# A change to a kernel

A Trainium2 kernel in raw Bass. Each change is traced through the code before it is run; then its result is given, and at the end why.

## The inputs

From the reference program:

~~~python
D_MODEL = 1024
BATCH = 1
SEQ = 256
DEPTH = 1
HEAD_DIM = 64
QBLOCK = 128
EPS = 1e-5
SWA_HEADS = 8
SWA_KV_HEADS = 2
SWA_WINDOW = 128
DIFF_HEADS = 4
NSA_HEADS = 8
NSA_KV_HEADS = 2
CMP_BLOCK = 32
CMP_STRIDE = 16
CMP_HIDDEN = 256
SEL_BLOCK = 64
SEL_TOPN = 16
SEL_QCHUNK = 32
NSA_WINDOW = 512
BRANCH_WIDTH = 512
N_BRANCHES = 3
N_EXPERTS = 32
TOP_K = 4
D_EXPERT = D_MODEL
SWIGLU_LIMIT = 7.0
SWIGLU_ALPHA = 1.702
MOE_BLOCK = 128
A_Q = SWA_HEADS * HEAD_DIM
A_KV = SWA_KV_HEADS * HEAD_DIM
B_QK = DIFF_HEADS * 2 * HEAD_DIM
B_V = DIFF_HEADS * 2 * HEAD_DIM
C_Q = NSA_HEADS * HEAD_DIM
C_KV = NSA_KV_HEADS * HEAD_DIM
NSA_GATES = NSA_HEADS * 3
MERGE_GATES = N_BRANCHES * D_MODEL
IN_SPLITS = (A_Q, A_KV, A_KV, B_QK, B_QK, B_V, C_Q, C_KV, C_KV, C_KV, C_KV, C_KV, C_KV, NSA_GATES, MERGE_GATES)
IN_WIDTH = sum(IN_SPLITS)
DEPTH_2 = 2
GRID_W = 64
CTX_LEN = 256
N_MOD = 9
D_FF = 2816
NA_HEADS = 8
NA_HEAD_DIM = 64
NA_WIDTH = NA_HEADS * NA_HEAD_DIM
NA_KH = 8
NA_KW = 16
def setup_inputs(seed=0):
    out = dict(first_inputs(seed))
    for name, value in second_inputs(seed + 1).items():
        if name != "x":
            out[name + "_2"] = value
    return out
def setup_inputs(seed=0):
    import zlib
    import numpy as np
    out = dict(_drawn_inputs(seed))
    spreads = {}
    factors = {'b_in': 3.574,
     'sinks': 7.095,
     'diff_lambda': 5.343,
     'cmp_pos': 5.94,
     'cmp_b1': 8.0,
     'cmp_b2': 8.0,
     'router_b': 3.652,
     'exp_b1': 8.0,
     'exp_b2': 8.0,
     'mod_b_2': 3.183,
     'norm_g_2': 3.962,
     'na_rpb_2': 8.0,
     'final_g_2': 2.865}
    for name, (base, spread) in spreads.items():
        noise = np.random.default_rng([zlib.crc32(name.encode()), seed]).standard_normal(out[name].shape)
        drawn = base * np.exp(spread * noise) if base else spread * noise
        out[name] = jnp.asarray(drawn.astype(out[name].dtype))
    for name, factor in factors.items():
        out[name] = (out[name] * factor).astype(out[name].dtype)
    return out
~~~

## The kernel

This version passes the check below. Parts that the changes do not touch are left out, as marked.

~~~python
from contextlib import ExitStack
import numpy as np
import concourse.bass as bass
from concourse import mybir
ALU = mybir.AluOpType
ACT = mybir.ActivationFunctionType
F32 = mybir.dt.float32
F32R = mybir.dt.float32r
BF16 = mybir.dt.bfloat16
I32 = mybir.dt.int32
AX_X = mybir.AxisListType.X
P = 128
D = 1024
T = 256
DC = D // P
TB = T // P
EPS1, EPS2 = 1e-5, 1e-6
HD = 64
N_EXPERTS, TOP_K = 32, 4
LIMIT, ALPHA = 7.0, 1.702
NCMP = (T - 32) // 16 + 1
LAM_INIT = 0.8 - 0.6 * 1.0
NEG = -1e30
FF = 2816
FC = FF // P
N_MOD = 9
GRID_W, ROWS = 64, T // 64
KW = 16
Z_QA, Z_QC, Z_QB, Z_KB, Z_KA, Z_VA, Z_VB, Z_KCM, Z_VCM, Z_KSL, Z_VSL, Z_KWN, Z_VWN, Z_GATE, Z_MERGE = (
# ... lines 30 to 37 stand in the diff
FFNS = [(0, 0), (0, 1), (1, 0), (2, 0), (3, 0)]
CAP = 64
# ... lines 40 to 50 left out
VEC_AT = {}
# ... lines 52 to 58 left out
CONST_AT = {}
# ... lines 60 to 64 left out
ATT = [(kind, blk, g) for kind in ("swa", "slc", "win", "diff") for blk in range(TB) for g in range(2)]
NA_STEPS = [(blk, pair) for blk in range(TB) for pair in range(4)]
MODS = [(1, 0, g, 1) for g in range(6)] + [(2, layer, g, 2 if (layer, g) < (0, 5) else 1)
# ... lines 68 to 74 stand in the diff
             "gather0", "gather1", "down1", "result", "resultb")
MOE_PLACES = (0, 1, 2, 3, 0, 1, 2, 3, 0, 1, 2, 3, 2, 1)
MU = {name: n for n, name in enumerate(MOE_UNITS)}
TURN_UNITS, TURN_SLOTS, TURN_SIGNALS = len(MOE_UNITS), len(MOE_SLOTS), 18
# ... lines 79 to 81 left out
MOE_RELEASE = [("units", MU[("gate0", "up0", "gate1", "up1", "down0", "down1")[j // 4]] + 1) if j % 4 == 3
               else ("slots", j // 4 * 3 + j % 4 + 1) for j in range(TURN_SLOTS)]
def mod_unit(n):
    return f"mod{n}"
def mods_ending(lo, hi):
    return [6 + s // 4 for s in range(lo, hi) if s % 4 == 3]
class Plan:
    def __init__(self):
        self.units, self.n_units = {}, 0
        self.slots, self.stream = {}, []
        self.released = {}
        self.n_slot_signals = 0
# ... lines 94 to 100 stand in the diff
        while len(self.place) < len(self.stream):
            s = len(self.place)
# ... lines 103 to 108 left out
    def unit(self, name, n=1):
        self.units[name] = self.n_units
        self.n_units += n
    def load(self, name, sources):
        self.slots[name] = len(self.stream)
        self.stream += sources
    def gemm(self, name, tensor, index, k_chunks, col0, cols, n_units, mods_every=0, mods_end=0, split=False):
        self.unit(name, n_units)
        self.slots[name] = []
        before = self.n_mod_slots
        for k in range(0, k_chunks, 2):
            self.slots[name].append(len(self.stream))
            if k + 2 < k_chunks:
                self.n_slot_signals += 1
                self.released[len(self.stream)] = ("slots", self.n_slot_signals)
            else:
                self.released[len(self.stream)] = ("units", self.n_units)
            if split:
                self.split_no[len(self.stream)] = len(self.split_at)
                self.split_at.append(len(self.stream))
            self.stream.append((tensor, index, k, 2, col0, cols))
            self.since_mods += 1
            if self.n_mod_slots < 4 * mods_end and self.since_mods >= mods_every:
                self.mod_slots(1)
                self.since_mods = 0
# ... lines 134 to 139 stand in the diff
            self.mod_at.append(len(self.stream))
            self.n_mod_slots += 1
            self.released[len(self.stream)] = ("mods", self.n_mod_slots)
            k = 2 * ((self.n_mod_slots - 1) % 4)
            self.stream.append(("mod_w" if block_ == 1 else "mod_w_2", layer, k, 2, g * D, D))
# ... lines 145 to 176 stand in the diff
    p.unit("norm1")
    p.unit("h_turn", 2)
# ... lines 179 to 183 left out
    while p.n_units % 4 != 2:
        p.pads.append(f"pad{len(p.pads)}")
# ... lines 186 to 192 stand in the diff
    p.n_units += TURN_UNITS * TURNS
    p.stream += [None] * (TURN_SLOTS * TURNS)
    p.n_slot_signals += TURN_SIGNALS * TURNS
    for j in range(TURN_SLOTS):
        kind, n = MOE_RELEASE[j]
# ... lines 198 to 201 left out
    p.n_units = p.moe_unit + 4 * max(PLACE_USES) * TURNS
    p.unit("norm2")
    p.unit("norm3")
    for e, (f, _) in enumerate(FFNS):
        if e >= 2:
            p.unit(f"norm{(7, 8, 10)[e - 2]}")
            p.since_mods = -2
# ... lines 209 to 218 stand in the diff
            p.gemm("even_vu", "even_w_in", 0, DC, D, D, 2, split=True)
            p.unit("norm6")
# ... lines 221 to 241 left out
    at, holder, buffers, earlier = 0, [None] * MOD_SUMS, [], []
# ... lines 243 to 245 left out
        earlier.append([holder[b] for b in mine])
# ... lines 247 to 251 left out
PLAN = make_plan()
U = PLAN.units
# ... lines 254 to 261 left out
        self.eng, self.sem, self.n, self.per_turn, self.turn, self.first = eng, sem, 0, 0, None, 0
# ... lines 263 to 267 left out
    def link(self, ins):
        self.done(ins)
        self.settle()
    def enter(self, turn, per_turn):
        self.turn, self.per_turn, self.first = turn, per_turn, self.n
    def leave(self, turns):
        assert self.n - self.first == self.per_turn, (self.n - self.first, self.per_turn)
        self.n, self.turn = self.first + turns * self.per_turn, None
def build(nc, ins, out):
    with ExitStack() as ctx:
# ... lines 278 to 280 left out
        def sem(name):
            if name not in sems:
                sems[name] = ctx.enter_context(nc.semaphore(name))
            return sems[name]
# ... lines 285 to 287 left out
        ring = sb("ring", [P, RING, SLOT])
        vecs = sb("vecs", [P, VEC_COLS])
        consts = sb("consts", [P, CONST_COLS])
        xT = sb("xT", [P, DC, T])
        hT_at = -(-nc.sbuf_base // 32) * 32
        hT = sb("hT", [P, DC, T])
        rstd = sb("rstd", [P, 2, T])
        cs = sb("cs", [P, DC])
        cs2 = sb("cs2", [P, DC, 2])
        mod1 = sb("mod1", [P, 6, DC])
# ... lines 298 to 300 left out
        small = sb("small", [P, 704])
# ... lines 302 to 306 left out
        def vec(name, *dims):
            at, width = VEC_AT[name]
            v = vecs[:, at:at + width]
            return v
# ... lines 311 to 313 left out
        ident, ones, before = const("ident"), const("ones"), const("before")
        def area(at, *dims):
            n = int(np.prod(dims))
            assert at + n <= ARENA, (at, n)
            v = arena[:, at:at + n]
            if len(dims) == 2:
                v = v.rearrange("p (a b) -> p a b", a=dims[0])
            if len(dims) == 3:
                v = v.rearrange("p (a b c) -> p a b c", a=dims[0], b=dims[1])
            return v
        zT = area(0, 29, T)
        vnat = area(7424, TB, 7 * P)
        alibi_full = area(9216, 1024).bitcast(BF16).rearrange("p (h k) -> p h k", h=8)
        alibi_near = area(10240, 1024).bitcast(BF16).rearrange("p (h k) -> p h k", h=8)
        o_nat = area(13312, TB, 3, 512)
        probs = area(16384, 2, 1024)
        probsT = area(18432, 1024)
# ... lines 331 to 337 stand in the diff
        cT = area(0, DC, T)
        acc = area(2048, DC, T)
        moe = {}
        at = 4096
# ... lines 342 to 382 left out
        psum_full = sem("psum_full")
        psum_free = [sem(f"psum_free{i}") for i in range(4)]
        dve_steps = sem("dve_steps")
        def unit(u):
            return psum[:, u % 4, :]
        def open_unit(pe, u, turn=None, per_turn=0, free=None):
            n = u // 4
            if turn is not None:
                pe.wait_ge((free or psum_free)[u % 4], turn * (per_turn // 4) + n)
            elif n:
                pe.wait_ge((free or psum_free)[u % 4], n)
        def await_unit(eng, u, turn=None, per_turn=0, full=None):
            eng.wait_ge(full or psum_full, u + 1 if turn is None else turn * per_turn + (u + 1))
        def await_freed(eng, u, turn=None, per_turn=0, free=None):
            n = u // 4 + 1
            eng.wait_ge((free or psum_free)[u % 4], n if turn is None else turn * (per_turn // 4) + n)
        def await_slot(pe, s):
            pe.wait_ge(landed[PLAN.place[s]], 16 * PLAN.landing[s])
        def await_release(eng, s):
            kind, n = PLAN.released[s]
            eng.wait_ge({"slots": slots_used, "units": psum_full, "mods": sem("mod_slots_used")}[kind], n)
        def slot_ap(s, rows=2, cols=D):
            return ring[:, PLAN.place[s], 0:rows * cols].rearrange("p (k n) -> p k n", k=rows)
# ... lines 406 to 431 left out
            def unit(self, name):
                return psum[:, MOE_PLACES[MU[name]], :]
            def await_unit(self, eng, name):
                eng.wait_ge(self.full, self.full_base + (MU[name] + 1))
            def await_freed(self, eng, name):
                place = MOE_PLACES[MU[name]]
                eng.wait_ge(self.free[place], self.free_base[place] + (USE_NO[MU[name]] + 1))
            def open_unit(self, eng, name):
                place = MOE_PLACES[MU[name]]
                eng.wait_ge(self.free[place], self.free_base[place] + USE_NO[MU[name]])
# ... lines 442 to 449 left out
            def await_slot(self, eng, j):
                place = PLAN.place[PLAN.moe_slot + j]
                times = j // RING2 + 1 if self.x else PLAN.landing[PLAN.moe_slot + j]
                eng.wait_ge((landed_x if self.x else landed)[place],
                            self.turn * (16 * TURN_SLOTS // RING2) + 16 * times)
# ... lines 455 to 463 left out
        def load_pair(sp, c, before_turn=None):
            for j, (name, e, k, half) in enumerate(MOE_SLOTS):
                if j < RING2 and before_turn:
                    before_turn(j)
                else:
                    c.await_used(sp, j - RING2)
                src = ins[name][c.experts[e]].rearrange("(k p) n -> p k n", p=P)[:, k:k + 2, half * D:(half + 1) * D]
                place = PLAN.place[PLAN.moe_slot + j]
                sp.dma_start(slot_ap(PLAN.moe_slot + j), src).then_inc((landed_x if c.x else landed)[place], 16)
# ... lines 473 to 481 left out
        landed_x = [sem(f"slot_landed_x{i}") for i in range(RING2)]
# ... lines 483 to 489 left out
        def _(sp):
            def stream(s0, s1):
                for s in range(s0, s1):
                    if PLAN.before[s] is not None:
# ... lines 494 to 499 stand in the diff
                    await_release(sp, PLAN.before[PLAN.moe_slot + j])
            load_pair(sp, first_turn(0), before_first)
# ... lines 502 to 504 left out
            with sp.If(many(sp) > CAP):
                sp.wait_ge(psum_full, PLAN.after_moe)
                rounds_loop(sp, None, lambda c, last=False: load_pair(sp, c))
                sp.wait_ge(full_x, TURN_UNITS + ROUND_UNITS * (ROUNDS - 1))
            stream(moe_end, len(PLAN.stream))
            sp.wait_ge(sem("h_ready"), len(PLAIN_NORMS))
            sp.dma_start(out.rearrange("(k p) t -> p k t", p=P), hT[:, :, :]).then_inc(sem("stored"), 16)
            sp.wait_ge(sem("stored"), 16)
        @block.gpsimd
        def _(pool):
# ... lines 515 to 517 left out
            pool.tensor_tensor(view, view, mask, ALU.add).then_inc(sem("rpb_masked"), 1)
# ... lines 519 to 521 left out
        @block.scalar
# ... lines 523 to 537 stand in the diff
                    if half is not None:
                        await_freed(act, U[NORM_AFTER[n]] + half)
                    act.activation(squares[:, chunks_, :], src[:, chunks_, :], ACT.Square).then_inc(
                        sem("squares_ready"), 1)
                await_freed(act, U[f"norm{n}"])
# ... lines 543 to 554 stand in the diff
            for m in range(2):
                for f in range(2):
                    last = act.activation(hidden[:, m, f, 0:2 * NCMP],
# ... lines 558 to 571 stand in the diff
                u = U[f"scores{s}"]
                act.wait_ge(sem("row_max_ready"), s + 1)
                for j in range(4):
                    src = unit(u)[:, j * T:j * T + kw]
                    last = act.activation(probs[:, s % 2, j * T:j * T + kw], src, ACT.Exp,
                                          bias=stats[:, 1, s, j:j + 1], accum_out=stats[:, 2, s, j:j + 1])
                last.then_inc(psum_free[u % 4], 1)
                if kind == "swa":
                    act.activation(stats[:, 3, s, :], stats[:, 3, s, :], ACT.Exp).then_inc(sem("sink_exp"), 1)
            def turned(s):
                kind, blk, g = ATT[s]
                u = U[f"turn{s}"]
                n = 4 * (blk + 1) * P
                await_unit(act, u)
# ... lines 586 to 594 stand in the diff
                u = U["branch_turn"] + b
# ... lines 596 to 610 stand in the diff
            norm(1, xT[:, :, :], hT[:, :, :])
# ... lines 612 to 616 left out
            for b in range(TB):
                act.wait_ge(sem("top_ready"), b + 1)
                act.activation(route[:, 128 + 32 * b:160 + 32 * b], route[:, 36 * b:36 * b + 32], ACT.Exp,
                               bias=route[:, 88 + b:89 + b]).then_inc(sem("route_exp"), 1)
            u = U["gate_turn"]
            await_unit(act, u)
            act.activation(gateT[0:N_EXPERTS, :], unit(u)[0:N_EXPERTS, 0:T], ACT.Copy).then_inc(psum_free[u % 4], 1)
# ... lines 624 to 631 left out
            def high(c, *slots):
                for j in slots:
                    c.await_used(act, j - HIGHS)
                    c.await_slot(act, j)
                    act.activation(high_ap(j, D), slot_ap(PLAN.moe_slot + j), ACT.Copy).then_inc(
                        sem("expert_high_ready" + c.x), 1)
            def experts(c, last=False):
# ... lines 639 to 646 left out
                def swish(e):
                    act.wait_ge(sem("gate_clamped" + c.x), c.turn * 2 + (e + 1))
                    act.activation(moe_buf("glu"), moe_buf("gate"), ACT.Silu, scale=ALPHA).then_inc(
# ... lines 650 to 734 left out
            act.wait_ge(sem("h_ready"), 3)
# ... lines 736 to 805 left out
        def _(pe):
            def gemm(name, k_chunks, n_chunks, operands, parts_ready=None):
                slots, u0 = PLAN.slots[name], U[name]
                n_units = sum(-(-n // 4) for _, _, n in operands)
                for u in range(n_units):
                    open_unit(pe, u0 + u)
                for k in range(k_chunks):
                    s = slots[k // 2]
                    if parts_ready and k % 2 == 0:
                        parts_ready(k)
                    if k % 2 == 0:
                        await_slot(pe, s)
                    w = slot_ap(s, 2, n_chunks * P)
                    u = u0
                    for rhs, c0, n in operands:
                        for j in range(n):
                            mm = pe.matmul(unit(u + j // 4)[:, (j % 4) * T:(j % 4 + 1) * T],
                                           w[:, k % 2, (c0 + j) * P:(c0 + j + 1) * P], rhs(k),
                                           start=(k == 0 and j % 2 == 0), stop=(k == k_chunks - 1),
                                           skip_group_check=True)
                            if k == k_chunks - 1 and (j % 4 == 3 or j == n - 1):
                                mm.then_inc(psum_full, 1)
                        u += -(-n // 4)
                    if k % 2 == 1 and k != k_chunks - 1:
                        mm.then_inc(slots_used, 1)
            def split_gemm(name, k_chunks, n_chunks, high, low, parts_ready=None, halves_last=False):
# ... lines 832 to 849 left out
                def await_parts(k):
                    if k % 2 == 0:
                        pe.wait_ge(sem("w_split"), PLAN.split_no[slots[k // 2]] + 1)
# ... lines 853 to 868 left out
            def mod_sum(n):
                conds = MODS[n][3]
                u = U[mod_unit(n)]
                pe.wait_ge(sem("mod_partials"), n + 1)
                open_unit(pe, u)
                for c in range(conds):
                    for j in range(DC):
                        at = j * conds + c
                        mm = pe.matmul(unit(u)[:, at:at + 1], mod_sums[:, MOD_BUFFERS[n][c], j * P:(j + 1) * P],
                                       ones[:, 0:1], start=True, stop=True)
                mm.then_inc(psum_full, 1)
            def mod_sums_of(name):
                for n in PLAN.mods_after[name]:
                    mod_sum(n)
            def norm(n, squares):
                u = U[f"norm{n}"]
                open_unit(pe, u)
                for k in range(DC):
                    if k == 0 or (k == 4 and n in NORM_AFTER):
                        pe.wait_ge(sem("squares_ready"), squares_before(n) + k // 4 + 1)
                    mm = pe.matmul(unit(u)[:, 0:T], ones, squares[:, k, :], start=(k == 0), stop=(k == DC - 1))
                mm.then_inc(psum_full, 1)
# ... lines 891 to 902 stand in the diff
                u = U["vnat"] + b
                open_unit(pe, u)
# ... lines 905 to 910 stand in the diff
            for m in range(2):
                for half in range(2):
                    await_slot(pe, PLAN.slots["cmp_w1"] + 2 * m + half)
# ... lines 914 to 918 left out
                                       blocks[:, m, j * 32:j * 32 + 31], start=(j == 0), stop=(j == 15))
# ... lines 920 to 925 stand in the diff
            for f in range(2):
                pe.matmul(unit(u)[:, 0:2 * NCMP], w2[:, 0, f, :], hidden[:, 0, f, 0:2 * NCMP],
                          start=(f == 0), stop=(f == 1))
            for g in range(2):
                for f in range(2):
                    mm = pe.matmul(unit(u)[0:NCMP, 512 + g * HD:512 + (g + 1) * HD],
                                   hidden[:, 1, f, g * NCMP:(g + 1) * NCMP], w2[:, 1, f, 0:HD],
# ... lines 933 to 938 stand in the diff
            for b in range(TB):
                for g in range(2):
                    rows = slice(64 * g, 64 * g + 64)
                    for j in range(4):
                        at = 512 * g + (b * 4 + j) * 16
# ... lines 944 to 949 stand in the diff
                open_unit(pe, u)
# ... lines 951 to 966 stand in the diff
                rows = slice(64 * g, 64 * g + 64)
                open_unit(pe, u)
                for j in range(4):
                    qz, kz = {"swa": (Z_QA + j, Z_KA), "slc": (Z_QC + j, Z_KSL), "win": (Z_QC + j, Z_KWN),
                              "diff": (Z_QB + j, Z_KB + j)}[kind]
# ... lines 972 to 978 stand in the diff
                await_freed(pe, U[f"scores{s}"])
                open_unit(pe, u)
                for j in range(4):
                    for kb in range(nb):
# ... lines 983 to 989 stand in the diff
                for j in range(4):
                    col = {"swa": HD * g, "slc": 5 * P + HD * g, "win": 6 * P + HD * g, "diff": P * (1 + j)}[kind]
                    for kb in range(nb):
                        mm = pe.matmul(unit(u)[:, j * dv:(j + 1) * dv], probsT[:, (j * nb + kb) * P:(j * nb + kb + 1) * P],
# ... lines 994 to 1003 stand in the diff
            for br in range(3):
                u = U["branch_turn"] + br
                open_unit(pe, u)
                for c in range(4):
                    for b in range(TB):
                        mm = pe.transpose(unit(u)[:, c * T + b * P:c * T + (b + 1) * P],
# ... lines 1010 to 1017 stand in the diff
            pe.wait_ge(sem("merged_ready"), 1)
# ... lines 1019 to 1021 left out
            pe.wait_ge(sem("h_ready"), 2)
            for b in range(TB):
# ... lines 1024 to 1027 left out
                mm.then_inc(psum_full, 1)
# ... lines 1029 to 1035 left out
            mm.then_inc(psum_full, 1)
# ... lines 1037 to 1045 left out
            pe.matmul(unit(u)[:, 2 * E:3 * E], ones, mask[:, E:2 * E], start=False, stop=True).then_inc(psum_full, 1)
# ... lines 1047 to 1051 left out
            mm.then_inc(psum_full, 1)
# ... lines 1053 to 1239 left out
            for s in range(len(NA_STEPS)):
# ... lines 1241 to 1259 left out
                mm.then_inc(psum_full, 1)
# ... lines 1261 to 1267 left out
            mm.then_inc(psum_full, 1)
# ... lines 1269 to 1283 left out
        def _(dve):
# ... lines 1285 to 1290 left out
            def free(ins_, u):
                ins_.then_inc(psum_free[u % 4], 1)
            def finish(ins_, u, done):
                free(ins_, u)
# ... lines 1295 to 1308 stand in the diff
                block_, layer, g, conds = MODS[n]
                s = PLAN.mod_at[i]
                await_slot(dve, s)
                w = slot_ap(s)
                for c in range(conds):
                    last_group = MOD_BUFFER_BEFORE[n][c]
                    if pair == 0 and last_group is not None:
                        await_unit(dve, U[mod_unit(last_group)])
# ... lines 1317 to 1332 left out
            def modulation(n):
# ... lines 1334 to 1345 left out
                at = (layer * N_MOD + g) * DC
                free(dve.tensor_tensor(m, unit(u)[:, 0:conds * DC].rearrange("p (k s) -> p k s", s=conds),
                                       wide(vec("mod_b2")[:, at:at + DC], conds), ALU.add), u)
                if g % 3 == 1:
                    await_freed(dve, u)
                    at = (layer * 3 + g // 3) * DC
                    link(dve.scalar_tensor_tensor(m, m, 1.0, wide(vec("norm_g2")[:, at:at + DC], conds), ALU.add,
                                                  ALU.mult))
# ... lines 1354 to 1369 stand in the diff
                                           rstd[:, 0:1, :].broadcast_to([P, n_chunks, T]), ALU.mult))
                    for k in range(first, first + n_chunks):
# ... lines 1372 to 1377 left out
                def low_part(part):
                    two = slice(2 * part, 2 * part + 2)
                    dve.wait_ge(sem("h_high_ready"), H_PARTS * (n - 3) + part + 1)
                    dve.tensor_tensor(h_low[:, two, :], dst[:, two, :], h_high[:, two, :].bitcast(F32),
                                      ALU.subtract).then_inc(sem("h_parts"), 1)
                if n in PLAIN_NORMS:
                    scaled(0, DC).then_inc(sem("h_ready"), 1)
                    return
                for part in range(H_PARTS):
                    scaled(2 * part, 2).then_inc(sem("h_whole"), 1)
# ... lines 1388 to 1394 stand in the diff
                for half in range(-(-nc_ // 4)):
# ... lines 1396 to 1398 left out
                    last = dve.tensor_tensor(zT[:, z:z + k, :], chunks(u, k), wide(vec("b_in")[:, z:z + k], T), ALU.add)
# ... lines 1400 to 1403 left out
            for m, z in enumerate((Z_KCM, Z_VCM)):
                dst = blocks[:, m, :].rearrange("p (j c) -> p j c", j=16)
                for g in range(2):
                    for odd in range(2):
                        for late in range(2):
                            src = zT[64 * g:64 * g + 64, z, 16 * late:16 * late + 16 * NCMP]
                            src = src.rearrange("p (c x) -> p x c", x=16)[:, odd::2, :]
# ... lines 1411 to 1416 left out
            dve.tensor_tensor(small[:, 192:196], unit(u)[:, 30:128:32], vec("cmp_b1"), ALU.add).then_inc(
# ... lines 1418 to 1426 left out
            for b in range(TB):
                cb = const("cmp_bias")[:, None, 16 * b:16 * b + NCMP].broadcast_to([P, 4, NCMP])
                for g in range(2):
                    src = unit(u)[:, 512 * g + 64 * b:512 * g + 64 * b + 64]
                    src = src.rearrange("p (h c) -> p h c", h=4)[:, :, 0:NCMP]
# ... lines 1432 to 1437 left out
            dve.tensor_tensor(cp, cp, wide(small[:, 360:376], NCMP), ALU.subtract).then_inc(sem("cmp_shifted"), 1)
# ... lines 1439 to 1442 left out
            for b in range(TB):
                cv = const("cmp_valid")[:, None, 16 * b:16 * b + NCMP].broadcast_to([P, 8, NCMP])
# ... lines 1445 to 1450 stand in the diff
                await_freed(dve, U["vnat"] + b)
                gates = small[:, 24 * b:24 * b + 24].rearrange("p (h r) -> p h r", h=8)
                last = dve.tensor_tensor(o_nat[:, b, 2, :].rearrange("p (h d) -> p h d", h=8),
# ... lines 1454 to 1459 stand in the diff
                kw = P * (blk + 1)
# ... lines 1461 to 1474 left out
            def attended(s):
                kind, blk, g = ATT[s]
                u = U[f"out{s}"]
                await_freed(dve, U[f"scores{s}"])
                if kind == "swa":
                    dve.wait_ge(sem("sink_exp"), [a[0] for a in ATT[:s + 1]].count("swa"))
# ... lines 1481 to 1517 left out
            dve.tensor_scalar(small[:, 400:408], small[:, 400:408], 1.0 / P, EPS1, ALU.mult, ALU.add).then_inc(
# ... lines 1519 to 1524 left out
                last = dve.tensor_tensor(ob, ob, vec("subln")[:, None, :].broadcast_to([P, 4, P]), ALU.mult)
            last.then_inc(sem("branches_ready"), 1)
            def mods_of(name):
                for i, s in enumerate(PLAN.mod_at):
                    if PLAN.slots[name][0] < s <= PLAN.slots[name][-1] + 1:
                        mod_slot(i)
# ... lines 1531 to 1543 stand in the diff
                        await_freed(dve, u)
# ... lines 1545 to 1775 left out
            dve.wait_ge(sem("h_ready"), 3)
# ... lines 1777 to 1893 left out
        at = np.cumsum([512, 128, 128, 512, 512, 512, 512, 128, 128, 128, 128, 128, 128, 24])
        qa, ka, va, qb, kb, vb, qc, kcm, vcm, ksl, vsl, kwn, vwn, gates, merge = np.split(w, at, axis=1)
# ... lines 1896 to 1900 left out
    vec = {
        "c": cols(a["c"]), "mod_b": cols(a["mod_b"]), "norm1": cols(a["norm1_g"]), "norm2": cols(a["norm2_g"]),
        "b_in": cols(mixer_columns(a["b_in"])), "final1": cols(a["final_g"]),
        "exp_b1": cols(a["exp_b1"]),
        "cmp_pos": cols(a["cmp_pos"]), "cmp_b1": cols(a["cmp_b1"]),
        "cmp_b2k": np.concatenate([a["cmp_b2"][0, 0]] * 2)[:, None], "cmp_b2v": rows(a["cmp_b2"][0, 1]),
# ... lines 1907 to 1931 left out
    ins = {}
    for name, v in arrays.items():
        arrays[name] = v = np.ascontiguousarray(v)
        ins[name] = nc.dram_tensor(f"in_{name}", v.shape, mybir.dt.from_np(v.dtype), kind="ExternalInput").ap()
# ... lines 1936 to 1939 left out
~~~

## The check

Each version is built for the chip and then run in the instruction-level simulator with its race detector on. The run must end, and the outputs must be finite and agree with the reference within bounds. A version can fail by a data race, a semaphore race, a deadlock, NaN or inf, wrong values, a read of memory that it has not written, or a refusal by the build. The simulator fills memory that was never written with NaN and refuses most reads of bytes that still belong to an earlier tile.

## Change 1, to the kernel above

~~~diff
--- before.py
+++ after.py
@@ -30,8 +30,9 @@
     0, 4, 8, 12, 16, 17, 18, 22, 23, 24, 25, 26, 27, 28, 29)
 Z_ALL = Z_MERGE + 3 * DC
 Z_V = [Z_VA, Z_VB, Z_VB + 1, Z_VB + 2, Z_VB + 3, Z_VSL, Z_VWN]
-Z_PASSES = [(0, 8), (8, 8), (16, 8), (24, 5)]
-RING = 12
+Z_PASSES = [(0, 8), (16, 8), (24, 5)]
+Z_PIECES = [8, 10, 12, 14]
+RING, RING1 = 12, 9
 SLOT = 2 * D
 RING2, HIGHS = 8, 4
 FFN_PASSES = ((0, 8), (8, 8), (16, 6))
@@ -68,7 +69,8 @@
                                            for layer in range(2) for g in range(N_MOD)]
 MOD_SUMS = 3
 ATT_MOD_SLOTS = [16 * s // len(ATT) for s in range(len(ATT) + 1)]
-L1_MODS = 6 + N_MOD
+L1_MODS = 6 + 6
+PIECE_STEPS = [s for s in range(len(ATT)) if s % 4 != 3]
 MOE_SLOTS = [("exp_w1", e, k, half) for e in range(2) for half in range(2) for k in range(0, DC, 2)] + \
             [("exp_w2", e, k, 0) for e in range(2) for k in range(0, DC, 2)]
 MOE_UNITS = ("gate0", "up0", "gate0_turn", "gate1", "up0_turn", "up1", "gate1_turn", "up1_turn", "down0",
@@ -94,7 +96,7 @@
         self.mod_at, self.n_mod_slots = [], 0
         self.place, self.landing, self.before = [], [], []
         self.since_mods = 0
-        self.holder, self.times, self.places = {}, {}, RING
+        self.holder, self.times, self.places = {}, {}, RING1
         self.split_at, self.split_no = [], {}
         self.mods_after = {}
     def placed(self):
@@ -134,6 +136,11 @@
         self.mods_after[name] = [n for n in range(len(MODS)) if before < 4 * n + 4 <= self.n_mod_slots]
         for n in self.mods_after[name]:
             self.unit(mod_unit(n))
+    def piece(self, name, z):
+        self.unit(name)
+        self.slots[name] = len(self.stream)
+        self.released[len(self.stream)] = ("units", self.n_units)
+        self.stream.append(("w_in", 0, 0, DC, z * P, 2 * P))
     def mod_slots(self, n):
         for _ in range(n):
             block_, layer, g, _ = MODS[self.n_mod_slots // 4]
@@ -145,32 +152,39 @@
 def make_plan():
     p = Plan()
     p.mod_slots(8)
+    p.unit("norm0")
     p.unit(mod_unit(0))
     p.unit(mod_unit(1))
-    p.unit("norm0")
     for n, (c0, nc_) in enumerate(Z_PASSES):
-        p.gemm(f"z{n}", "w_in", 0, DC, c0 * P, nc_ * P, 2, mods_every=1, mods_end=6)
+        p.gemm(f"z{n}", "w_in", 0, DC, c0 * P, nc_ * P, 2, mods_every=1, mods_end=5)
     p.unit("vnat", 2)
     p.load("cmp_w1", [("cmp_w1", kv, 8 * half, 8, 0, 256) for kv in range(2) for half in range(2)])
+    p.piece("zpiece0", 8)
     p.unit("cmp_hidden")
     for s in range(4):
         p.released[p.slots["cmp_w1"] + s] = ("units", p.n_units)
+    p.piece("zpiece1", 10)
     p.unit("cmp_kv")
+    p.piece("zpiece2", 12)
     p.unit("cmp_scores")
+    p.mod_slots(4)
+    p.piece("zpiece3", 14)
     p.unit("cmp_turn", 2)
+    p.unit("scores0")
     p.unit("cmp_out")
-    p.unit("scores0")
+    p.unit(mod_unit(5))
     for s in range(len(ATT)):
+        p.unit(f"turn{s}")
         if s + 1 < len(ATT):
             p.unit(f"scores{s + 1}")
         p.mod_slots(ATT_MOD_SLOTS[s + 1] - ATT_MOD_SLOTS[s])
-        p.unit(f"turn{s}")
         p.unit(f"out{s}")
+        if s in PIECE_STEPS:
+            p.piece(f"mpiece{PIECE_STEPS.index(s)}", Z_MERGE + 2 * PIECE_STEPS.index(s))
         for n in mods_ending(*ATT_MOD_SLOTS[s:s + 2]):
             p.unit(mod_unit(n))
     p.unit("branch_turn", 3)
     for b in range(3):
-        p.gemm(f"merge{b}", "w_in", 0, DC, (Z_MERGE + b * DC) * P, D, 2, mods_every=1, mods_end=L1_MODS)
         p.gemm(f"branch{b}", "w_branch", b, 4, 0, D, 2, mods_every=1, mods_end=L1_MODS)
     p.gemm("w_out", "w_out", 0, DC, 0, D, 2, mods_every=1, mods_end=L1_MODS)
     assert p.n_mod_slots == 4 * L1_MODS
@@ -186,7 +200,7 @@
         p.unit(p.pads[-1])
     p.unit("gather", 2)
     p.placed()
-    p.high_before = [p.holder[RING2 + m] for m in range(HIGHS)]
+    p.high_before = [p.holder[at] for at in range(RING2, RING1)]
     p.places, p.next = RING2, RING2 - 1
     p.moe_unit, p.moe_slot, p.moe_signals = p.n_units, len(p.stream), p.n_slot_signals
     assert p.moe_unit % 4 == 0
@@ -209,10 +223,10 @@
         for ab in range(2):
             for n, (c0, nc_) in enumerate(FFN_PASSES):
                 p.gemm(f"ffn{e}_{'ab'[ab]}{n}", "ffn_w13", f, DC, ab * FF + c0 * P, nc_ * P, 2,
-                       mods_every=3, mods_end=len(MODS), split=True)
+                       mods_every=2, mods_end=len(MODS), split=True)
         if e < 2:
             p.unit(f"norm{4 + e}")
-        p.gemm(f"ffn{e}_out", "ffn_w2", f, FC, 0, D, 2, mods_every=3, mods_end=len(MODS), split=True)
+        p.gemm(f"ffn{e}_out", "ffn_w2", f, FC, 0, D, 2, mods_every=2, mods_end=len(MODS), split=True)
         assert e < 3 or p.n_mod_slots == 4 * len(MODS)
         if e == 1:
             p.gemm("even_qk", "even_w_in", 0, DC, 0, D, 2, split=True)
@@ -331,7 +345,7 @@
         blocks = area(13312, 2, 16 * 32)
         cmpP = area(14336, TB * 8, 16)
         cmpPT = area(16384, 2048)
-        gm = area(0, 3 * DC, T)
+        gm = ring[:, RING1:RING, :].rearrange("p s (c t) -> p (s c) t", t=T)
         oT = area(9216, 12, T)
         merged = area(13312, DC, T)
         merge_tmp = area(15360, 4, T)
@@ -494,6 +508,7 @@
                         await_release(sp, PLAN.before[s])
                     entry = PLAN.stream[s]
                     sp.dma_start(slot_ap(s, entry[3], entry[5]), source(entry)).then_inc(landed[PLAN.place[s]], 16)
+            sp.dma_start(xT[:, :, :], ins["xT"].rearrange("(k p) t -> p k t", p=P)).then_inc(sem("x_landed"), 16)
             stream(0, PLAN.moe_slot)
             def before_first(j):
                 if PLAN.before[PLAN.moe_slot + j] is not None:
@@ -523,15 +538,10 @@
         def _(act):
             act.dma_start(vecs[:, :], ins["vecs"]).then_inc(sem("vecs_landed"), 16)
             act.dma_start(consts[:, :], ins["consts"]).then_inc(sem("consts_landed"), 16)
-            act.dma_start(xT[:, :, :], ins["xT"].rearrange("(k p) t -> p k t", p=P)).then_inc(sem("x_landed"), 16)
-            act.dma_start(alibi_full, ins["alibi_full"]).then_inc(sem("alibi_landed"), 16)
-            act.dma_start(alibi_near, ins["alibi_near"]).then_inc(sem("alibi_landed"), 16)
             act.wait_ge(sem("vecs_landed"), 16)
             act.activation(cs[:, :], vec("c"), ACT.Silu).then_inc(sem("cond_ready"), 1)
             act.activation(cs2[:, :, :], vec("cond2").rearrange("p (k s) -> p k s", s=2), ACT.Silu).then_inc(
                 sem("cond_ready"), 1)
-            act.wait_ge(sem("lambda_dots"), 1)
-            act.activation(small[:, 412:414], small[:, 410:412], ACT.Exp).then_inc(sem("lambda_exp"), 1)
             def norm(n, src, squares):
                 halves = [(slice(0, 4), 0), (slice(4, 8), 1)] if n in NORM_AFTER else [(slice(0, DC), None)]
                 for chunks_, half in halves:
@@ -543,12 +553,28 @@
                 act.activation(rstd[:, 1, :], rstd[:, 0, :], ACT.Sqrt).then_inc(sem("root_ready"), 1)
             act.wait_ge(sem("x_landed"), 16)
             norm(0, xT[:, :, :], hT[:, :, :])
+            act.wait_ge(sem("lambda_dots"), 1)
+            act.activation(small[:, 412:414], small[:, 410:412], ACT.Exp).then_inc(sem("lambda_exp"), 1)
+            await_unit(act, U[mod_unit(1)])
+            act.dma_start(alibi_full, ins["alibi_full"]).then_inc(sem("alibi_landed"), 16)
+            act.dma_start(alibi_near, ins["alibi_near"]).then_inc(sem("alibi_landed"), 16)
             for b in range(TB):
                 u = U["vnat"] + b
                 await_unit(act, u)
                 act.activation(vnat[:, b, :], unit(u)[:, 0:7 * P], ACT.Copy)
                 act.activation(small[:, 24 * b:24 * b + 24], unit(u)[:, 7 * P:7 * P + 24],
                                ACT.Sigmoid).then_inc(psum_free[u % 4], 1)
+            def piece(name, z, dst):
+                u = U[name]
+                await_unit(act, u)
+                for j in range(2):
+                    last = act.activation(dst[:, j, :], unit(u)[:, j * T:(j + 1) * T], ACT.Identity,
+                                          bias=vec("b_in")[:, z + j:z + j + 1])
+                last.then_inc(psum_free[u % 4], 1)
+            def z_piece(n):
+                z = Z_PIECES[n]
+                piece(f"zpiece{n}", z, zT[:, z:z + 2, :])
+            z_piece(0)
             hidden = small[:, 64:192].rearrange("p (m f c) -> p m f c", m=2, f=2)
             cmp_bias = small[:, 192:196]
             act.wait_ge(sem("cmp_bias_ready"), 1)
@@ -558,14 +584,16 @@
                                           unit(U["cmp_hidden"])[:, (2 * m + f) * 32:(2 * m + f) * 32 + 2 * NCMP],
                                           ACT.Gelu_apprx_tanh, bias=cmp_bias[:, 2 * m + f:2 * m + f + 1])
             last.then_inc(psum_free[U["cmp_hidden"] % 4], 1)
+            z_piece(1)
+            z_piece(2)
             act.wait_ge(sem("cmp_shifted"), 1)
             act.activation(cmpP[:, :, 0:NCMP], cmpP[:, :, 0:NCMP], ACT.Exp).then_inc(sem("cmp_exp"), 1)
+            z_piece(3)
             for n in range(2):
                 u = U["cmp_turn"] + n
                 await_unit(act, u)
                 act.activation(cmpPT[0:NCMP, 1024 * n:1024 * n + 1024], unit(u)[0:NCMP, :], ACT.Copy).then_inc(
                     psum_free[u % 4], 1)
-            await_unit(act, U["cmp_out"])
             def exps(s):
                 kind, blk, g = ATT[s]
                 kw = P * (blk + 1)
@@ -586,9 +614,16 @@
                 act.activation(probsT[:, 0:n], unit(u)[:, 0:n], ACT.Copy).then_inc(psum_free[u % 4], 1)
             exps(0)
             for s in range(len(ATT)):
+                turned(s)
                 if s + 1 < len(ATT):
                     exps(s + 1)
-                turned(s)
+                if s in PIECE_STEPS:
+                    n = PIECE_STEPS.index(s)
+                    piece(f"mpiece{n}", Z_MERGE + 2 * n, gm[:, 2 * n:2 * n + 2, :])
+            for b in range(3):
+                await_freed(act, U[f"mpiece{4 * b + 3}"])
+                some = gm[:, b * DC:(b + 1) * DC, :]
+                act.activation(some, some, ACT.Sigmoid).then_inc(sem("merge_gates"), 1)
             act.wait_ge(sem("subln_mean"), 1)
             act.activation(small[:, 400:408], small[:, 400:408], ACT.Sqrt).then_inc(sem("subln_root"), 1)
             for b in range(3):
@@ -596,15 +631,6 @@
                 await_unit(act, u)
                 act.activation(oT[:, 4 * b:4 * b + 4, :], unit(u).rearrange("p (c t) -> p c t", c=4),
                                ACT.Copy).then_inc(psum_free[u % 4], 1)
-            for b in range(3):
-                for n in range(DC):
-                    u = U[f"merge{b}"] + n // 4
-                    z = Z_MERGE + b * DC + n
-                    await_unit(act, u)
-                    last = act.activation(gm[:, b * DC + n, :], unit(u)[:, (n % 4) * T:(n % 4 + 1) * T],
-                                          ACT.Sigmoid, bias=vec("b_in")[:, z:z + 1])
-                    if n % 4 == 3:
-                        last.then_inc(psum_free[u % 4], 1)
             act.wait_ge(sem("x_ready"), 1)
             act.dma_start(cT, ins["ctxT"].rearrange("(k p) t -> p k t", p=P)).then_inc(sem("ctx_landed"), 16)
             act.dma_start(b2_rows[0:N_EXPERTS, :], ins["exp_b2"]).then_inc(sem("b2_landed"), 16)
@@ -891,12 +917,16 @@
             def h_rhs(k):
                 return hT[:, k, :]
             pe.wait_ge(sem("consts_landed"), 16)
+            norm(0, hT)
             mod_sum(0)
             mod_sum(1)
-            norm(0, hT)
-            pe.wait_ge(sem("h_ready"), 1)
+            def first_parts(k):
+                if k < DC - 2:
+                    pe.wait_ge(sem("h0_parts"), k // 2 + 1)
+                else:
+                    pe.wait_ge(sem("h_ready"), 1)
             for n, (c0, nc_) in enumerate(Z_PASSES):
-                gemm(f"z{n}", DC, nc_, [(h_rhs, 0, nc_)])
+                gemm(f"z{n}", DC, nc_, [(h_rhs, 0, nc_)], first_parts if n == 0 else None)
                 mod_sum(2 + n)
             pe.wait_ge(sem("z_ready"), len(Z_PASSES))
             for b in range(TB):
@@ -905,6 +935,17 @@
                 for n, z in enumerate(Z_V + [Z_GATE]):
                     mm = pe.transpose(unit(u)[:, n * P:(n + 1) * P], zT[:, z, b * P:(b + 1) * P], ident)
                 mm.then_inc(psum_full, 1)
+            def piece(name):
+                u, s = U[name], PLAN.slots[name]
+                open_unit(pe, u)
+                await_slot(pe, s)
+                w = slot_ap(s, DC, 2 * P)
+                for k in range(DC):
+                    for j in range(2):
+                        mm = pe.matmul(unit(u)[:, j * T:(j + 1) * T], w[:, k, j * P:(j + 1) * P], hT[:, k, :],
+                                       start=(k == 0 and j == 0), stop=(k == DC - 1), skip_group_check=True)
+                mm.then_inc(psum_full, 1)
+            piece("zpiece0")
             pe.wait_ge(sem("blocks_ready"), 1)
             u = U["cmp_hidden"]
             open_unit(pe, u)
@@ -920,6 +961,7 @@
             mm.then_inc(psum_full, 1)
             hidden = small[:, 64:192].rearrange("p (m f c) -> p m f c", m=2, f=2)
             w2 = vec("cmp_w2").rearrange("p (m f c) -> p m f c", m=2, f=2)
+            piece("zpiece1")
             await_freed(pe, U["cmp_hidden"])
             u = U["cmp_kv"]
             open_unit(pe, u)
@@ -933,6 +975,7 @@
                                    start=(f == 0), stop=(f == 1))
             mm.then_inc(psum_full, 1)
             kcT, vc = small[:, 200:230], small[:, 232:360]
+            piece("zpiece2")
             await_freed(pe, U["cmp_kv"])
             u = U["cmp_scores"]
             open_unit(pe, u)
@@ -944,6 +987,7 @@
                         mm = pe.matmul(unit(u)[:, at:at + NCMP], zT[rows, Z_QC + j, b * P:(b + 1) * P],
                                        kcT[rows, g * NCMP:(g + 1) * NCMP], start=True, stop=True)
             mm.then_inc(psum_full, 1)
+            piece("zpiece3")
             pe.wait_ge(sem("cmp_probs"), 1)
             for b in range(TB):
                 u = U["cmp_turn"] + b
@@ -951,16 +995,6 @@
                 for h in range(8):
                     mm = pe.transpose(unit(u)[0:NCMP, h * P:(h + 1) * P], cmpP[:, b * 8 + h, 0:NCMP], ident)
                 mm.then_inc(psum_full, 1)
-            u = U["cmp_out"]
-            open_unit(pe, u)
-            for b in range(TB):
-                await_freed(pe, U["cmp_turn"] + b)
-                for h in range(8):
-                    g = h // 4
-                    mm = pe.matmul(unit(u)[:, b * 512 + h * HD:b * 512 + (h + 1) * HD],
-                                   cmpPT[0:NCMP, (b * 8 + h) * P:(b * 8 + h + 1) * P],
-                                   vc[0:NCMP, g * HD:(g + 1) * HD], start=True, stop=True)
-            mm.then_inc(psum_full, 1)
             def scores(s):
                 kind, blk, g = ATT[s]
                 u = U[f"scores{s}"]
@@ -972,7 +1006,7 @@
                     mm = pe.matmul(unit(u)[:, j * T:j * T + P * (blk + 1)], zT[rows, qz, blk * P:(blk + 1) * P],
                                    zT[rows, kz, 0:P * (blk + 1)], start=True, stop=True)
                 mm.then_inc(psum_full, 1)
-            def turn_and_apply(s):
+            def turn(s):
                 kind, blk, g = ATT[s]
                 nb = blk + 1
                 u = U[f"turn{s}"]
@@ -983,7 +1017,10 @@
                         mm = pe.transpose(unit(u)[:, (j * nb + kb) * P:(j * nb + kb + 1) * P],
                                           probs[:, s % 2, j * T + kb * P:j * T + (kb + 1) * P], ident)
                 mm.then_inc(psum_full, 1)
-                await_freed(pe, u)
+            def apply(s):
+                kind, blk, g = ATT[s]
+                nb = blk + 1
+                await_freed(pe, U[f"turn{s}"])
                 u = U[f"out{s}"]
                 open_unit(pe, u)
                 dv = P if kind == "diff" else HD
@@ -994,10 +1031,26 @@
                                        vnat[:, kb, col:col + dv], start=(kb == 0), stop=(kb == nb - 1))
                 mm.then_inc(psum_full, 1)
             scores(0)
+            u = U["cmp_out"]
+            open_unit(pe, u)
+            for b in range(TB):
+                await_freed(pe, U["cmp_turn"] + b)
+                for h in range(8):
+                    g = h // 4
+                    mm = pe.matmul(unit(u)[:, b * 512 + h * HD:b * 512 + (h + 1) * HD],
+                                   cmpPT[0:NCMP, (b * 8 + h) * P:(b * 8 + h + 1) * P],
+                                   vc[0:NCMP, g * HD:(g + 1) * HD], start=True, stop=True)
+            mm.then_inc(psum_full, 1)
+            mod_sum(5)
+            for n in range(len(Z_PIECES)):
+                await_freed(pe, U[f"zpiece{n}"])
             for s in range(len(ATT)):
+                turn(s)
                 if s + 1 < len(ATT):
                     scores(s + 1)
-                turn_and_apply(s)
+                apply(s)
+                if s in PIECE_STEPS:
+                    piece(f"mpiece{PIECE_STEPS.index(s)}")
                 for n in mods_ending(*ATT_MOD_SLOTS[s:s + 2]):
                     mod_sum(n)
             pe.wait_ge(sem("branches_ready"), 1)
@@ -1010,8 +1063,6 @@
                                           o_nat[:, b, br, c * P:(c + 1) * P], ident)
                 mm.then_inc(psum_full, 1)
             for br in range(3):
-                gemm(f"merge{br}", DC, DC, [(h_rhs, 0, DC)])
-                mod_sums_of(f"merge{br}")
                 await_freed(pe, U["branch_turn"] + br)
                 gemm(f"branch{br}", 4, DC, [(lambda k, br=br: oT[:, 4 * br + k, :], 0, DC)])
                 mod_sums_of(f"branch{br}")
@@ -1295,14 +1346,6 @@
                 await_freed(dve, u)
                 dve.sem_inc(sem(done), 1)
             dve.wait_ge(sem("vecs_landed"), 16)
-            lp = vec("lambda").rearrange("p (n d) -> p n d", n=4)
-            lam = small[:, 414:415]
-            link(dve.tensor_tensor(lp[:, 0::2, :], lp[:, 0::2, :], lp[:, 1::2, :], ALU.mult))
-            dve.tensor_reduce(small[:, 410:412], lp[:, 0::2, :], AX_X, ALU.add).then_inc(sem("lambda_dots"), 1)
-            dve.wait_ge(sem("lambda_exp"), 1)
-            link(dve.tensor_tensor(lam, small[:, 413:414], small[:, 412:413], ALU.subtract))
-            link(dve.tensor_scalar(lam, lam, -LAM_INIT, None, ALU.add))
-            link(dve.tensor_scalar(vec("subln"), vec("subln"), 1.0 - LAM_INIT, None, ALU.mult))
             dve.wait_ge(sem("cond_ready"), 2)
             def mod_slot(i):
                 n, pair = divmod(i, 4)
@@ -1354,16 +1397,14 @@
                 if g in (2, 8):
                     await_freed(dve, u)
                     link(dve.tensor_scalar(m, m, 0.5, None, ALU.mult))
-            for i in range(8):
-                mod_slot(i)
-            modulation(0)
-            modulation(1)
-            def norm(n, src, dst, scale, shift, eps):
+            def root(n, eps):
                 u = U[f"norm{n}"]
                 await_unit(dve, u)
                 free(dve.tensor_scalar(rstd[:, 0, :], unit(u)[:, 0:T], 1.0 / D, eps, ALU.mult, ALU.add), u)
                 dve.wait_ge(sem("root_ready"), n + 1)
                 link(dve.reciprocal(rstd[:, 0, :], rstd[:, 1, :]))
+            def norm(n, src, dst, scale, shift, eps):
+                root(n, eps)
                 def scaled(first, n_chunks):
                     some = slice(first, first + n_chunks)
                     link(dve.tensor_tensor(dst[:, some, :], src[:, some, :],
@@ -1388,7 +1429,27 @@
                     if part:
                         low_part(part - 1)
                 low_part(H_PARTS - 1)
-            norm(0, xT[:, :, :], hT[:, :, :], mod1[:, 1, :], mod1[:, 0, :], EPS1)
+            for i in range(4):
+                mod_slot(i)
+            root(0, EPS1)
+            link(dve.tensor_tensor(hT[:, :, :], xT[:, :, :], rstd[:, 0:1, :].broadcast_to([P, DC, T]), ALU.mult))
+            lp = vec("lambda").rearrange("p (n d) -> p n d", n=4)
+            lam = small[:, 414:415]
+            link(dve.tensor_tensor(lp[:, 0::2, :], lp[:, 0::2, :], lp[:, 1::2, :], ALU.mult))
+            dve.tensor_reduce(small[:, 410:412], lp[:, 0::2, :], AX_X, ALU.add).then_inc(sem("lambda_dots"), 1)
+            for i in range(4, 8):
+                mod_slot(i)
+            modulation(0)
+            modulation(1)
+            for k in range(DC):
+                last = dve.tensor_scalar(hT[:, k, :], hT[:, k, :], mod1[:, 1, k:k + 1], mod1[:, 0, k:k + 1], ALU.mult,
+                                         ALU.add)
+                if k % 2:
+                    last.then_inc(sem("h0_parts") if k != DC - 1 else sem("h_ready"), 1)
+            dve.wait_ge(sem("lambda_exp"), 1)
+            link(dve.tensor_tensor(lam, small[:, 413:414], small[:, 412:413], ALU.subtract))
+            link(dve.tensor_scalar(lam, lam, -LAM_INIT, None, ALU.add))
+            link(dve.tensor_scalar(vec("subln"), vec("subln"), 1.0 - LAM_INIT, None, ALU.mult))
             for n, (c0, nc_) in enumerate(Z_PASSES):
                 for i in range(8 + 4 * n, 12 + 4 * n):
                     mod_slot(i)
@@ -1445,6 +1506,8 @@
                 last = dve.tensor_tensor(cmpP[:, 8 * b:8 * b + 8, 0:NCMP], cmpP[:, 8 * b:8 * b + 8, 0:NCMP], cv,
                                          ALU.mult)
             last.then_inc(sem("cmp_probs"), 1)
+            for i in range(20, 24):
+                mod_slot(i)
             u = U["cmp_out"]
             await_unit(dve, u)
             for b in range(TB):
@@ -1454,6 +1517,7 @@
                                          unit(u)[:, 512 * b:512 * b + 512].rearrange("p (h d) -> p h d", h=8),
                                          gates[:, :, 0:1].broadcast_to([P, 8, HD]), ALU.mult)
             free(last, u)
+            modulation(5)
             dve.wait_ge(sem("alibi_landed"), 32)
             def soft(s):
                 kind, blk, g = ATT[s]
@@ -1531,13 +1595,12 @@
                 for n in PLAN.mods_after[name]:
                     modulation(n)
             for br in range(3):
-                mods_of(f"merge{br}")
                 mods_of(f"branch{br}")
                 for half in range(2):
                     u = U[f"branch{br}"] + half
                     gate = gm[:, br * DC + 4 * half:br * DC + 4 * half + 4, :]
                     dst = merged[:, 4 * half:4 * half + 4, :]
-                    await_freed(dve, U[f"merge{br}"] + half)
+                    dve.wait_ge(sem("merge_gates"), br + 1)
                     await_unit(dve, u)
                     if br == 0:
                         free(dve.tensor_tensor(dst, chunks(u), gate, ALU.mult), u)
~~~

### Trace

1. The diff in order.
- Constants: `Z_PASSES` loses (8,8); `Z_PIECES` is added; `RING1 = 9`; `L1_MODS` 15 to 12; `PIECE_STEPS`.
- Plan: block-1 stream on 9 places; `piece`; norm0 before mod0/mod1; units reordered around cmp and attention; merge gemms gone; `high_before` covers place 8 only; FFN `mods_every` 3 to 2.
- `gm` moves from the arena to ring places 9..11.
- SP: the xT load moves here.
- ACT: lambda and alibi issue later; `piece`; `turned(s)` before `exps(s+1)`; a separate in-place sigmoid with `merge_gates`; the `cmp_out` wait is dropped.
- PE: norm0 first, `first_parts`, pieces, cmp_out after scores0, turn/scores/apply order.
- DVE: `root`, split h0 work, later lambda, mod slots 20..23 and modulation(5) around cmp_out, `merge_gates` wait.

2. Does PE's issue order equal the unit order, given that `psum_full` is counted by `u + 1`? Plan: norm0=0, mod0=1, mod1=2, z0=3,4, mod2=5, z1=6,7, mod3=8, z2=9,10, mod4=11, vnat=12,13, zpiece0=14, cmp_hidden=15, zpiece1=16, cmp_kv=17, zpiece2=18, cmp_scores=19, zpiece3=20, cmp_turn=21,22, scores0=23, cmp_out=24, mod5=25, turn0=26, scores1=27, out0=28, mpiece0=29, turn1=30. PE issues `norm(0)`, `mod_sum(0)`, `mod_sum(1)`, then exactly this list. Step 3 has no piece and ends with mod6=41; mpiece3 becomes 45. The orders agree.

3. Mod slots: 8, then 4 per z pass gives 20, `p.mod_slots(4)` gives 24, attention gives 40. Branch gemms have two slots each: 42, 44, 46; w_out brings 48 = 4*12, so the assertion holds. `mods_after` is [10] for branch1 and [11] for w_out. `mods_ending` starts at 6, which matches 24 slots. In the FFNs, 48 slots remain; about 17 fit per FFN of 35 slots, so ffn0 and ffn1 supply about 34, which covers layer 0's g 6..8 before ffn2, and the rest fits in ffn2. Closed.

4. Could an FFN gemm with two completed groups wait on itself through a sum buffer? ffn_out has 11 slots, so at most 6 mod slots, touching groups n, n+1, n+2. With three buffers and one condition each from n=11 on, n+2 reuses that of n-1, summed after an earlier gemm. Two mod units u+2,u+3 need units u-2,u-1 freed, which belong to earlier work. The interleaving inside the split gemms is left out.

5. PSUM opens: z0's unit 4 needs norm0 freed, done by `root(0)` after mod slots 0..3. Unit 14 needs 10 (DVE); 16 needs vnat0 (ACT); 19 needs 15, freed after `z_piece(0)`; 20 needs 16 from `z_piece(1)`; 22 needs 18; 24 needs 20, ACT's `z_piece(3)` before the turns; 29 needs 25, freed by `modulation(5)`, whose partials come from slots 20..23 issued before DVE waits for cmp_out. Later, 45 needs 41, the mod6 unit. No cycle appears.

6. Pieces: a slot holds 8*256 = 2048 = SLOT elements. The unit's first bank takes 512 fp32 columns. `start=(k == 0 and j == 0)` clears the bank's bits; j=1 then finds clear bits and overwrites, the idiom the Trainium skill's PSUM page allows for disjoint columns. Release is `("units", n_units)` after the unit is counted, hence u+1. Closed.

7. Stream places: cmp_w1 is 32..35, zpiece0 36, zpiece1 37, zpiece2 38, mod slots 39..42, zpiece3 43. With 9 places, 41 waits on 32 (cmp_hidden full), 43 on 34, 45 on 36. Each points at work PE reaches earlier.

8. `cmpPT = area(16384, 2048)` and `probs = area(16384, 2, 1024)` are the same bytes, and ACT's `await_unit(act, U["cmp_out"])` is gone. Does exps(0) overwrite cmpPT under PE's cmp_out reads? `exps` waits `row_max_ready` >= 1, which comes from soft(0) on DVE, and DVE reaches soft only after `await_unit(dve, u)` for cmp_out. The removed wait is carried through DVE.

9. New attention order. turned(s) writes probsT after turn(s) is full, and turn(s) follows apply(s-1) on PE, so psum_full covers the probsT reads. exps(s+1) writes probs[(s+1)%2], last read by turn(s-1). out1=32 needs out0 freed by DVE. ACT now takes turned(s) first, which needs exps(s) and work of earlier steps but not soft(s+1), so a DVE order of soft(s+1) then attended(s) still progresses.

10. zT chunks 8..15 are ACT-written. Their only readers are the diff scores at s=12..15; PE executes `await_freed(pe, U[f"zpiece{n}"])` for all four before the loop. vnat uses 17..21, 25, 27, 28 and cmp uses 4..7, 22, 23, all from the three remaining passes.

11. gm: 3*2048 columns = 24 chunks of 256. Twelve pieces at s%4 != 3 fill chunks 0..23, bias columns 29..52. The sigmoid for b waits mpiece(4b+3) freed; ACT is strict FIFO per the Trainium skill's TensorE page, so the earlier pieces are complete. DVE waits `merge_gates` >= br+1. Block-1 DMAs use places 0..8 only. ACT's later high writes follow its `x_ready` wait, after the gm reads. The code consuming `high_before` is left out.

12. h0: root_ready follows ACT's x_landed wait, so DVE's xT read is ordered; the product overwrites the squares only after norm0 is full. hT is linked before the in-place scaling. PE needs h0_parts 1, 2, 3 at k=0, 2, 4 and h_ready at k=6; DVE raises h0_parts after chunks 1, 3, 5 and h_ready after 7. The immediate read of mod1[:,1] depends on modulation(1) ending linked; the block-1 branch is left out, while the printed block-2 one links. That is the thinnest place.

13. Lambda: ACT finishes norm(0) before waiting lambda_dots; DVE's root needs that norm, then raises lambda_dots, and only after h_ready waits lambda_exp. No loop. alibi is waited to 32 before soft.

14. Forecast: no fault follows from the printed lines. The riskiest new access is exps(0) over cmpPT, closed by DVE's `await_unit` on cmp_out ahead of row_max_ready. Residual doubt is the hidden end of modulation(1) and the high_before user. A pass is expected.

Verdict before the run: it passes the check (chance of passing: 82 in 100).

### Result

The version passed the check. It also gave the right result on a Trainium2 chip.

## Why change 1 passed

A near version failed with a data race:

~~~text
RaceCondition: Single-core race (core 0)
READ(ring) without proper synchronization with prior op WRITE(ring) which is Activation instruction #134, but this READ is only synchronized with Activation instructions through #133.
Prior Instruction I-1709 : ACT Activation wait:S[psum_full]>=86 out=[dt.float32@ring_set+24064:[[24576, 128], [1, 256]]] in=[dt.float32@psum_set+1024:[[4096, 128], [1, 256]], dt.float32@vecs_set+123:[[2694, 128], [1, 1]], 1, 0] func=ActivationFunctionType.Identity 
[cut]
~~~

From that version to this one:

~~~diff
--- before.py
+++ after.py
@@ -622,4 +622,5 @@
                     piece(f"mpiece{n}", Z_MERGE + 2 * n, gm[:, 2 * n:2 * n + 2, :])
             for b in range(3):
+                await_freed(act, U[f"mpiece{4 * b + 3}"])
                 some = gm[:, b * DC:(b + 1) * DC, :]
                 act.activation(some, some, ACT.Sigmoid).then_inc(sem("merge_gates"), 1)
~~~

The easiest break is ACT's in-place gate step: `act.activation(some, some, ACT.Sigmoid)` reads `gm` chunks that `piece` wrote on the same engine. `await_freed(act, U[f"mpiece{4 * b + 3}"])` protects it. For b=2 it awaits `mpiece11`, unit 26+4·14+3 = 85, so count 85//4+1 = 22 on `psum_free[1]`. ACT raises that count on the second activation of the piece, the chunk 23 write.

The near version lacks only that line. Its message names an Identity activation with `wait:S[psum_full]>=86` (unit 85) writing `ring` at 24064. `gm` starts at 9·2048 = 18432, and (24064−18432)/256 = 22, the first chunk of `mpiece11`. The unprinted reader is likely the b=2 Sigmoid over chunks 16 to 23. Only `turned(15)` waits between them on ACT, and its waits do not cover #134.

The rule comes from the message: ACT's program order alone does not order a read after its own engine's write. The Trainium skill's VectorE page agrees, reporting same-engine reads measured stale without a semaphore, a ScalarE accumulator output used as `scale` among them. What this missing wait would do on a chip was not run.

The trace in hindsight. The forecast was right. Step 11 decided it: it names the wait on mpiece(4b+3) before each Sigmoid and gets chunks 0..23 and bias columns 29..52 right. Its FIFO remark serves only to extend that wait to earlier pieces; alone, FIFO would not order the read, as the near run shows. Step 14 ranked the `cmpPT` overwrite as riskiest, while the near run failed at the Sigmoid read that step 11 had closed.

Recounts agree: mod6=41, mpiece3=45, slots 32 to 43, and 48 = 4·12 mod slots. Step 7's reuse pairs assume the left-out placement code. Steps 4, 11 and 12 leave the split-gemm interleaving, the user of `high_before` and the end of `modulation(1)` to hidden lines; the pass settles those doubts for this version.

To carry over. When a fused activation is split into a write and a later in-place pass on the same engine, check that the second pass stands behind an explicit drain or a wait that covers the last write it reads, since queue order alone is not accepted.
